# A change to a kernel

A Trainium2 kernel in raw Bass. Each change is traced through the code before it is run; then its result is given, and at the end why.

## The inputs

From the reference program:

~~~python
D_MODEL = 1024
BATCH = 1
SEQ = 512
DEPTH = 1
CHUNK = 64
N_LEFT_CHUNKS = 8
BAND = (N_LEFT_CHUNKS + 1) * CHUNK
A_HEADS = 8
A_HEAD_DIM = 64
A_WIDTH = A_HEADS * A_HEAD_DIM
REL_CLIP = 256
B_HEADS = 8
B_HEAD_DIM = 64
B_WIDTH = B_HEADS * B_HEAD_DIM
IDX_HEADS = 8
IDX_DIM = 32
TOPK_MAX = 256
Q_BLOCK = 128
ROPE_THETA = 500000.0
ROT_DIM_B = B_HEAD_DIM // 4
ROT_DIM_IDX = IDX_DIM // 4
EPS = 1e-6
NEG = -1e30
SPLIT_SIZES = (
    A_WIDTH, A_WIDTH, A_WIDTH, A_WIDTH,
    B_WIDTH, B_HEAD_DIM, B_HEAD_DIM, B_WIDTH,
    IDX_HEADS * IDX_DIM, IDX_DIM, IDX_HEADS,
    D_MODEL, D_MODEL,
)
IN_WIDTH = sum(SPLIT_SIZES)
DEPTH_2 = 2
N_MIXERS = 2
N_A_LAYERS = (DEPTH_2 + 1) // 2
N_B_LAYERS = DEPTH_2 // 2
HG_HEADS = 6
HG_KDIM = 128
HG_VDIM = 128
HG_CHUNK = 64
HG_F = HG_HEADS * HG_KDIM
HG_V = HG_HEADS * HG_VDIM
MLA_HEADS = 6
MLA_Q_LORA = 384
MLA_KV_LORA = 256
MLA_NOPE = 128
MLA_ROPE = 64
MLA_QK = MLA_NOPE + MLA_ROPE
MLA_VDIM = 128
ROPE_THETA_2 = 10000.0
MIX_W = 768
def setup_inputs(seed=0):
    out = dict(first_inputs(seed))
    for name, value in second_inputs(seed + 1).items():
        if name != "x":
            out[name + "_2"] = value
    return out
def setup_inputs(seed=0):
    import zlib
    import numpy as np
    out = dict(_drawn_inputs(seed))
    spreads = {}
    factors = {'norm_gain': 3.452,
     'b_merge': 8.0,
     'rel_bias': 5.569,
     'mix_norm_g_2': 3.402,
     'ffn_norm_g_2': 2.84,
     'mem_norm_g_2': 8.0,
     'mem_q_norm_g_2': 8.0,
     'mem_k_norm_g_2': 8.0,
     'conv_b_2': 2.913,
     'hg_lb_logits_2': 2.902,
     'hg_out_norm_g_2': 4.622,
     'mla_qa_norm_g_2': 8.0,
     'mla_kva_norm_g_2': 8.0,
     'mla_q_norm_g_2': 8.0,
     'mla_k_norm_g_2': 8.0}
    for name, (base, spread) in spreads.items():
        noise = np.random.default_rng([zlib.crc32(name.encode()), seed]).standard_normal(out[name].shape)
        drawn = base * np.exp(spread * noise) if base else spread * noise
        out[name] = __import__('jax').numpy.asarray(drawn.astype(out[name].dtype))
    for name, factor in factors.items():
        out[name] = (out[name] * factor).astype(out[name].dtype)
    return out
~~~

## The kernel

This version passes the check below. Parts that the changes do not touch are left out, as marked.

~~~python
import itertools
from contextlib import ExitStack
import numpy as np
import concourse.bass as bass
from concourse import mybir
F32 = mybir.dt.float32
F32R = mybir.dt.float32r
I32 = mybir.dt.int32
I8 = mybir.dt.int8
ALU = mybir.AluOpType
ACT = mybir.ActivationFunctionType
P = 128
TOK = 512
# ... lines 14 to 22 left out
DH = 64
NHEAD = 8
IDXH = 8
IDXD = 32
# ... lines 27 to 31 left out
RING = 4
# ... lines 33 to 46 left out
        self.slabs, self.banks, self.kts, self.empties = slabs, banks, kts, empties
        self.done = slabs[-1] + 1
    def bank(self, t=0):
        return PLACE[self.banks[t]]
def plan_stream():
    jobs, emptied, place, before, n, u, at_ = {}, [], [], [], 0, 0, 0
    count = {"act": 0, "dve": 0}
    latest = {}
    def add(name, nslab, nbank, kts, who, among=(0, 1, 2, 3)):
# ... lines 56 to 58 left out
        for _ in range(nbank):
# ... lines 60 to 62 left out
            at_ = at_ % len(among) + 1
# ... lines 64 to 77 left out
    at_ = 0
    for k in range(KD):
        add(f"za{k}", 1, 1, KD, "act", (2, 4))
    at_ = 0
# ... lines 82 to 99 left out
    at_ = 0
# ... lines 101 to 104 left out
    at_ = 0
# ... lines 106 to 128 left out
    at_ = 0
    add("uv0", 1, NT, 2, "act", (3, 2, 0, 1))
    at_ = 0
    add("uv1", 1, NT, 2, "act", (0, 1, 4, 3))
    at_ = 0
    ffn(1)
    return jobs, emptied, place, before, n
JOBS, EMPTIED, PLACE, BEFORE, NSLAB = plan_stream()
# ... lines 137 to 157 left out
HEADS, GROUPS = plan_heads()
# ... lines 159 to 177 left out
def build(nc, stream, xt_in, memt_in, pars, convp, consts, rope_tabs, toep, masks8, resets, cz_in, pos_in, out):
    with ExitStack() as ctx:
        BASE = 16512
        KB = 1024
        def at(name, shape, kb, dt=F32):
            return nc.alloc_sbuf_tensor_at(name, shape, dt, offset=BASE + int(kb * KB))
        def bank(name):
            return ctx.enter_context(nc.psum_tensor(name, [P, TOK], F32))
        def sem(name):
            return ctx.enter_context(nc.semaphore(name))
# ... lines 188 to 193 left out
        CONST = at("CONST", [P, 7, P], 80)
        IDENT, ONES, BONES, ROTB, ROTI, ROTM, CHB = (CONST[:, i, :] for i in range(7))
# ... lines 196 to 204 left out
        TMP = at("TMP", [P, 2, TOK], 110)
        ST = at("ST", [P, 32], 114)
        NR = at("NR", [P, NT, 1], 114.25)
        HR = at("HR", [P, 2, 24, 1], 114.375)
        KS = at("KS", [P, 1, NT], 114.625)
        MX8 = at("MX8", [P, 8], 114.75)
        A0 = 115
        QA = at("QA", [P, 4, TOK], A0 + 0)
# ... lines 213 to 218 left out
        IQ = at("IQ", [P, 2, TOK], A0 + 48)
        IK = at("IK", [P, TOK], A0 + 52)
        COSI = at("COSI", [P, TOK], A0 + 54)
        SINI = at("SINI", [P, TOK], A0 + 56)
        KBT = at("KBT", [P, TOK], A0 + 58)
        COSB = at("COSB", [P, TOK], A0 + 60)
        SINB = at("SINB", [P, TOK], A0 + 62)
        PT2 = at("PT2", [P, 2, TOK], A0 + 60)
        VB = at("VB", [P, NT, DH], A0 + 64)
# ... lines 228 to 233 stand in the diff
        KAS = at("KAS", [P, NHEAD, TOK], A0 + 0, F32R)
        KAL = at("KAL", [P, NHEAD, TOK], A0 + 71, F32R)
        KBH = at("KBH", [P, TOK], A0 + 56, F32R)
        KBL = at("KBL", [P, TOK], A0 + 90, F32R)
# ... lines 238 to 247 left out
        ROOT0 = at("ROOT0", [P, TOK], A0 + 88)
# ... lines 249 to 253 left out
        HB = at("HB", [P, HG, TOK], A0 + 0)
# ... lines 255 to 270 left out
        QN = at("QN", [P, MLH, TOK], A0 + 0)
        KN = at("KN", [P, MLH, TOK], A0 + 16)
# ... lines 273 to 303 left out
        HALF = [slice(0, DH), slice(DH, P)]
# ... lines 305 to 308 left out
        SC = [bank(f"SC{i}") for i in range(2)]
        TB = bank("TB")
        OB = bank("OB")
        DB = [DBS[:, i, :] for i in range(4)] + [TB[:, :]]
        RB = [TB, OB]
        RH = [RS, SB[:, 1, :]]
# ... lines 315 to 337 left out
        raw_in = [sem(f"raw_in{i}") for i in range(RING)]
# ... lines 339 to 342 left out
        slab_used = sem("slab_used")
        act_emptied = sem("act_emptied")
# ... lines 345 to 350 left out
        tabs_in = sem("tabs_in")
# ... lines 352 to 393 left out
        x_again = sem("x_again")
        rscaled = sem("rscaled")
        root_sq = sem("root_sq")
        sum_made = sem("sum_made")
# ... lines 398 to 406 stand in the diff
        ilog_done = sem("ilog_done")
        irelu_done = sem("irelu_done")
        iacc_done = sem("iacc_done")
        qk_done = sem("qk_done")
# ... lines 411 to 458 left out
        dve_chain = sem("dve_chain")
# ... lines 460 to 522 left out
        def steps_l():
            for j in range(0, MLH, 2):
                for i in range(NT):
                    for e in range(2):
# ... lines 527 to 529 left out
                        yield dict(rq=HR[:, GROUPS["qn"][0] % 2, c, :],
                                   both=HR[:, GROUPS["qn"][0] % 2, c - e:c - e + 2, 0], qk=[(QN[:, h, P * i:P * i + P], KN[:, h, 0:w]),
# ... lines 532 to 566 left out
        def _(sp):
            sp.dma_start(RAW[:, 0, :], stream[0]).then_inc(raw_in[0], 16)
            for k in range(0, KD, 2):
                sp.dma_start(X[:, k, :], xt_in[k]).then_inc(x_in[k], 16)
            sp.dma_start(RAW[:, 1, :], stream[1]).then_inc(raw_in[1], 16)
            sp.dma_start(CONST[:, :, :], consts).then_inc(consts_in, 16)
            for j in range(2, RING):
                sp.dma_start(RAW[:, j, :], stream[j]).then_inc(raw_in[j], 16)
            for i, t in enumerate((COSI, SINI, COSB, SINB)):
                sp.dma_start(t[:, :], rope_tabs[i]).then_inc(tabs_in, 16)
            sp.dma_start(CZ[:, :], cz_in).then_inc(tabs_in, 16)
            sp.dma_start(CW[:, :, :, :], convp).then_inc(tabs_in, 16)
            def load(j, n):
                sp.wait_ge(lo_done, n - RING + 1)
                sp.dma_start(RAW[:, j, :], stream[n]).then_inc(raw_in[j], 16)
            def loads(first, end):
                a, b = -(-first // RING), end // RING
                for n in range(first, a * RING):
                    load(n % RING, n)
                with sp.Fori(a, b) as it:
                    for j in range(RING):
                        sp.wait_ge(lo_done, it * RING + (j - RING + 1))
                        sp.dma_start(RAW[:, j, :], stream[bass.ds(it * RING + j, 1)].rearrange("o p n -> (o p) n")
                                     ).then_inc(raw_in[j], 16)
                for n in range(b * RING, end):
                    load(n % RING, n)
# ... lines 593 to 600 stand in the diff
                load(n % RING, n)
            sp.wait_ge(roped, 9)
            sp.wait_ge(act_emptied, EMPTIED[JOBS["uqr0"].banks[1]][1])
            swap(QRT, QR[:, 0:2, :], qr_turned[0])
            load((n + 1) % RING, n + 1)
            sp.wait_ge(act_emptied, EMPTIED[JOBS["uqr1"].banks[0]][1])
            swap(QRT2, QR[:, 2, :], qr_turned[1])
            loads(n + 2, NSLAB)
            for m in range(KD):
                sp.wait_ge(dve_emptied, EMPTIED[JOBS[f"dn1{m}"].banks[0]][1])
                sp.dma_start(out[m], X[:, m, :]).then_inc(out_done, 16)
            sp.wait_ge(out_done, 16 * KD)
        @block.gpsimd
        def _(pool):
# ... lines 615 to 619 left out
            def lows(first, end):
                a, b = -(-first // RING), end // RING
                if b <= a:
                    for n in range(first, end):
                        low(n % RING, n)
                    return
                for n in range(first, a * RING):
                    low(n % RING, n)
                with pool.Fori(a, b) as it:
                    for j in range(RING):
                        low(j, it * RING + j)
                for n in range(b * RING, end):
                    low(n % RING, n)
            def low_in_halves(n):
                a, b = slice(0, SLAB // 2), slice(SLAB // 2, SLAB)
                pool.wait_ge(hi_half, HALVED.index(n) + 1)
                nc.gpsimd.tensor_tensor(WL[:, n % SPLIT, a], RAW[:, n % RING, a], WH[:, n % SPLIT, a].bitcast(F32),
                                        ALU.subtract).then_inc(lo_half, 1)
                pool.wait_ge(hi_done, n + 1)
# ... lines 639 to 644 stand in the diff
                pool.wait_ge(qa_high, p + 1)
                nc.gpsimd.tensor_tensor(QAL[:, p, :], QA[:, p, :], QS[:, 2 * p, :].bitcast(F32),
                                        ALU.subtract).then_inc(qa_low, 1)
            def key_rest(p):
# ... lines 649 to 651 left out
            n = JOBS["qa3"].done
            lows(2, n)
            for p in range(4):
                low(n % RING, n)
                n += 1
                query_rest(p)
            low(n % RING, n)
            n += 1
            for p in KEY_ORDER:
                low(n % RING, n)
# ... lines 662 to 664 left out
            pool.wait_ge(roped, 4)
# ... lines 666 to 713 left out
        def _(pe):
            mm = nc.tensor.matmul
            def wait_empty(u):
                if BEFORE[u] is not None:
                    who, c = EMPTIED[BEFORE[u]]
                    pe.wait_ge(act_emptied if who == "act" else dve_emptied, c)
# ... lines 720 to 722 left out
            def feature_tiles(name, hi, lo, n=TOK, xready=None, inputs=None):
# ... lines 724 to 727 left out
                for k in range(job.kts):
# ... lines 729 to 741 left out
                    if k % 8 == 7 or k == job.kts - 1:
                        last.then_inc(slab_used, 1)
# ... lines 744 to 747 left out
            def packed_tiles(name, operands, part=None):
# ... lines 749 to 752 left out
                for a, (hi, lo) in enumerate(operands):
                    wait_empty(job.banks[a])
# ... lines 755 to 761 left out
                    if a == len(operands) - 1:
                        last.then_inc(slab_used, 1)
# ... lines 764 to 769 left out
            def token_tiles(name, hi, lo, n, tiles=NT, xready=None, part=None):
                job = JOBS[name]
                per = job.kts // len(job.slabs)
                for j, sl in enumerate(job.slabs):
                    s = sl % SPLIT
                    for kk in range(per):
# ... lines 776 to 782 left out
                        for t in range(tiles):
                            if k == 0:
                                wait_empty(job.banks[t])
# ... lines 786 to 792 left out
                        if kk == per - 1:
                            last.then_inc(slab_used, 1)
# ... lines 795 to 810 left out
            def norm_sum(q, n=TOK):
                pe.wait_ge(acc_done, ACC[q] + (KD - 1 if q in SQB else 1))
                if q == 3:
                    sum_cols(SC[0][:, 4:8], TMP[:, 1, 0:n], ONES[:, 0:1]).then_inc(ss_done, 1)
                else:
                    sum_cols(SC[0], PB[:, 0 if q in SQB else 2, 0:n], ONES[:, 0:1]).then_inc(ss_done, 1)
            def norm_spread(q, n=TOK):
                pe.wait_ge(rs_ready, rooted(q) + 1)
                if q == 3:
                    spread(OB, TMP[:, 0, 0:n]).then_inc(rs_spread, 1)
                else:
                    spread(SC[1], RS[:, 0:n]).then_inc(rs_spread, 1)
            def attention(seg, banks_read, beside=None, pieces=lambda k: 2 * (k >= 2), third=(), turned=()):
# ... lines 824 to 836 left out
                for k in range(n + 3 + late):
                    if k < n:
# ... lines 839 to 858 left out
                        for a, s in ([(a, s) for s in pair for a in parts] if pair[0]["kind"] == "m1" else itertools.product(parts, pair)):
                            last = mm(s["score"][:, 0:s["w"]], *s["qk"][a], start=(a == 0), stop=(a == len(s["qk"]) - 1))
# ... lines 861 to 870 left out
                    if 2 <= k < n + 2:
# ... lines 872 to 875 left out
                        for wait in turned if k == 2 else ():
                            pe.wait_ge(*wait)
                        for e, s in enumerate(pair):
                            pe.wait_ge(nrm_done, s["g"] + 1)
# ... lines 880 to 890 stand in the diff
                q0, names, m, nt = GROUPS[group]
                bank_, c0 = SUMS_AT[group]
                idxs = HEADS[names[a]][1]
                c = c0 + m * nt * a
                o, idx = bank_[:, c:c + m * nt], idxs[part]
                mat = BONES[:, 0:P:DH] if m == 2 else ONES[:, 0:1]
                sq = (TMP[:, int(names[a][2]) % 2, :] if group[:2] == "ho" else square_at(idx))[:, 0:P * nt]
                pe.wait_ge(hs_sq, idx + 1)
                if group == "qn":
                    o = bank_[:, c0 + 8 * (a // 2) + (a % 2) * (part == 0):c0 + 8 * (a // 2) + 8]
                    mat = BONES[:, 0:P:DH] if part else mat
                    sum_cols(o, sq, mat, part == 1 and a == 0, part == 0 and a == MLH - 1, 2).then_inc(hs_ss, 1)
                else:
                    sum_cols(o, sq, mat, part == 0, part == len(idxs) - 1).then_inc(hs_ss, 1)
            def head_spread(name, bank_=None):
# ... lines 906 to 911 left out
                src = HB[:, int(name[2]), :] if group[:2] == "ho" else RH[q % 2]
                if group == "mk":
                    c = slice(MEM * (q % 2), MEM * (q % 2) + MEM)
                    bank_, src = (SC[1], OB)[q // 2][:, c], RH[q // 2][:, c]
                spread(bank_ if bank_ is not None else (SC[1], OB)[q % 2], src[:, 0:n]).then_inc(hs_rb, 1)
            pe.wait_ge(zeros_set, 1)
            for _ in range(4):
                mm(OB[:, :], PT[:, 0, 0:P], PT[:, 0, :], start=True, stop=True)
            feature_job("vbiw", xh, xl, xready=0)
            feature_job("iq0", xh, xl)
            pe.wait_ge(consts_in, 16)
            for k, _ in enumerate(feature_tiles("iq1", xh, xl)):
                if k == 6:
                    norm_sum(0)
                    pe.wait_ge(*emptied("vbiw"))
                    for t in range(NT):
                        last = nc.tensor.transpose(TB[:, 128 * t:128 * t + 72], SQ[0:72, 1, P * t:P * t + P],
                                                   IDENT[0:72, 0:72])
                    last.then_inc(vb_turned, 1)
# ... lines 931 to 947 stand in the diff
                        r = slice(IDXD * h, IDXD * h + IDXD)
                        mm(LOGIT[h][:, 0:P * (i + 1)], IQ[r, four, P * i:P * i + P], IK[r, 0:P * (i + 1)],
                           start=True, stop=True).then_inc(ilog_done, 1)
                        n += 1
# ... lines 952 to 957 left out
            pe.wait_ge(*emptied("ka3", dve_emptied))
            pe.wait_ge(*emptied("va"))
            gates = itertools.chain(*(feature_tiles(k, xh, xl) for k in [f"za{k}" for k in range(KD)] + ["zb0"]))
            attention(segments["ab"], [], gates, lambda k: 2 if k < 32 else 1, turned=[emptied("gb3"), (roped, 8)])
# ... lines 962 to 1060 left out
            def output_spread(a):
                pe.wait_ge(*((ho_out, 4), (ho_out, 5), emptied("hg4", dve_emptied), (lv_cp, 59), (lv_cp, 60), (ho_out, 6))[a])
# ... lines 1063 to 1068 left out
            for h in range(HG):
                tiles = GATE_AT.get(h, [1, 2, 3, 4, 5, 7, 7, 8])
                for l in range(10):
                    if l:
                        level(h, l)
                    if h and l == 6:
                        if h == 1:
                            pe.wait_ge(*emptied("hg0", dve_emptied))
# ... lines 1077 to 1232 left out
        def _(act):
            A = nc.scalar.activation
            split_next = [0]
            def high(n, turn=0, turns=0):
                if n >= SPLIT:
                    act.wait_ge(slab_used, turn * turns + (n - SPLIT + 1))
                act.wait_ge(raw_in[n % RING], turn * (16 * turns // RING) + 16 * (n // RING + 1))
                if n in HALVED:
                    A(WH[:, n % SPLIT, 0:SLAB // 2], RAW[:, n % RING, 0:SLAB // 2], ACT.Copy).then_inc(hi_half, 1)
                    A(WH[:, n % SPLIT, SLAB // 2:], RAW[:, n % RING, SLAB // 2:], ACT.Copy).then_inc(hi_done, 1)
                else:
                    A(WH[:, n % SPLIT, :], RAW[:, n % RING, :], ACT.Copy).then_inc(hi_done, 1)
            def split_past(name):
                while split_next[0] < JOBS[name].done + SPLIT:
                    high(split_next[0])
                    split_next[0] += 1
# ... lines 1249 to 1252 left out
            def job_ready(name):
                split_past(name)
                act.wait_ge(slab_used, JOBS[name].done)
            def evac(name, dst, func=ACT.Copy, t=0, width=TOK, **kw):
                job_ready(name)
                A(dst, DB[JOBS[name].bank(t)][:, 0:width], func, **kw).then_inc(act_emptied, 1)
            def norm_squares(ni, src, ready, n=TOK, tiles=range(KD)):
                for k in tiles:
# ... lines 1261 to 1263 left out
                    A(SQ[:, k % 2, 0:n] if k else PB[:, 0, 0:n], src(k), ACT.Square).then_inc(sq_done, 1)
# ... lines 1265 to 1273 left out
            def late_tile(k, dk, b, gain, final=None):
# ... lines 1275 to 1281 left out
                A(flat(X[:, dk, :]), DB[b][:, :], ACT.Copy).then_inc(x_back, 1)
            def head_square(idx, src, n=TOK):
# ... lines 1284 to 1289 left out
                A(square_at(idx)[:, 0:n], src, ACT.Square).then_inc(hs_sq, 1)
# ... lines 1291 to 1299 left out
            def attention(seg, after=None, ending=None, outputs=False):
                n = len(seg)
                def high_out(pair):
                    for s in pair:
                        if s["last"]:
                            act.wait_ge(pv_done, s["g"] // 2 + 1)
                            A(YH1[:, s["grp"] + 6 * (s["kind"] == "m1"), :], s["bank"][:, :], ACT.Copy).then_inc(o_high, 1)
                for k in range(n + 1):
# ... lines 1308 to 1319 left out
                    if k >= 1:
# ... lines 1321 to 1326 left out
                        A(pt, tb, ACT.Copy).then_inc(pt_done, 1)
# ... lines 1328 to 1345 left out
            split_past("vbiw")
            norm_squares(0, lambda k: X[:, k, :], lambda k: None, tiles=(4, 5))
            split_past("iq0")
            norm_squares(0, lambda k: X[:, k, :], lambda k: None, tiles=(6, 7))
            job_ready("vbiw")
            act.wait_ge(acc_done, ACC[0] + KD - 1)
# ... lines 1352 to 1357 stand in the diff
            turned = TB[:, :].rearrange("p (t n) -> p t n", n=P)
            act.wait_ge(col_ready, 1)
            for t in range(NT):
                A(IW[:, t, :], turned[:, t, DH:DH + IDXH], ACT.Identity, scale=ST[:, 20 + t:21 + t])
# ... lines 1362 to 1374 stand in the diff
            def first_key_high(p):
                act.wait_ge(dve_emptied, EMPTIED[JOBS[f"ka{p}"].banks[0]][1])
                A(key_high(p, 0), KA[:, p, :], ACT.Copy).then_inc(ka_high, 1)
            def rows_to(out, src, done):
                act.dma_start(out.bitcast(F32), src.bitcast(F32)).then_inc(done, 16)
            low_half, high_half = HALF
            even, odd = slice(0, NHEAD, 2), slice(1, NHEAD, 2)
            split_past("qa0")
            split_past("qa1")
            act.wait_ge(xl_done, KD)
            n = 0
            for i in range(1, NT):
                w = P * (i + 1)
                for h in range(IDXH):
# ... lines 1389 to 1404 left out
                    if n in (4, 8):
                        split_past(f"qa{n // 4 + 1}")
                    elif n % 4 == 0:
                        split_past(f"ka{n // 4 - 3}")
# ... lines 1409 to 1414 stand in the diff
                first_key_high(p)
            while split_next[0] < JOBS["va"].done + SPLIT - 1:
                if split_next[0] == JOBS["va"].done:
                    act.wait_ge(ka_low, 2)
# ... lines 1419 to 1422 left out
            for t in range(NT):
                if t < NT - 1:
                    act.wait_ge(va_part, t + 1)
                else:
                    split_past("va")
                A(VA[:, t, :], DB[JOBS["va"].bank(t)][:, :], ACT.Identity, scale=NR[:, t, :]).then_inc(act_emptied, 1)
            act.wait_ge(ka_low, 4)
            for k in range(4):
                if k < 2:
                    for half in HALF:
                        rows_to((KAS, KAL)[k][half, odd, :], (KAS, KAL)[k][high_half, even, :], ka_moved)
                evac(f"qb{k}", QB[:, k, :], scale=DH ** -0.5)
# ... lines 1435 to 1437 left out
            def turn_rows(h):
                for to, at_ in ((DH * h, DH * h + 8), (DH * h + 8, DH * h)):
                    act.dma_start(QBT[to:to + 8, :, :], QB[at_:at_ + 8, :, :]).then_inc(qb_turned, 16)
            act.wait_ge(turn_clear, 1)
            act.wait_ge(act_emptied, EMPTIED[JOBS["qb3"].banks[0]][1])
# ... lines 1443 to 1447 left out
            def query_high(p):
                act.wait_ge(roped, 5 + p)
                for e, r in enumerate(HALF):
                    A(QS[r, 2 * p + e, :], QB[r, p, :], ACT.Copy).then_inc(qs_high, 1)
# ... lines 1452 to 1457 left out
            def next_bias(s):
                done, at_ = divmod(s["g"] // 2 - 5, 4)
# ... lines 1460 to 1467 left out
            act.wait_ge(act_emptied, EMPTIED[JOBS["za7"].banks[0]][1])
# ... lines 1469 to 1496 left out
            def memory_values(l):
                job_ready(f"mv{l}")
                for t in range(2):
                    A(MVT[l][:, t, :], DB[JOBS[f"mv{l}"].bank(t)][:, 0:MEM], ACT.Identity, scale=ST[:, 28 + t:29 + t]
                      ).then_inc(act_emptied, 1)
            def memory_squares(l):
                for k in range(2):
                    act.wait_ge(dve_emptied, EMPTIED[JOBS[f"mk{l}{k}"].banks[0]][1])
# ... lines 1505 to 1519 left out
            act.wait_ge(act_emptied, EMPTIED[JOBS["qm01"].banks[0]][1])
            for k in range(2):
                head_square(HEADS[f"qm0{k}"][1][0], QM[:, k, :])
            for k in range(HG):
# ... lines 1524 to 1530 left out
                A(HK[:, k, :], b[:, :], ACT.Sigmoid, scale=-1.0).then_inc(act_emptied, 1)
                if k in (1, 2):
                    A(QMS0[HALF[k - 1], k - 1:4:2, :], QM[HALF[k - 1], :, :], ACT.Copy).then_inc(qm0_high, 1)
                if k in (3, 4):
                    act.wait_ge(hs_done, HEADS["mk01"][0] + 1)
                    for half in (HALF[k - 3], HALF[4 - k]):
                        A(MKH0[half, k - 3:4:2, :], MKT[0][HALF[k - 3], :, :], ACT.Copy).then_inc(mk0_high, 1)
            for k in range(HG):
                if k == 4:
                    split_past("hq0")
                act.wait_ge(act_emptied, EMPTIED[JOBS[f"hf{k}"].banks[0]][1])
                A(HB[:, k, :], HB[:, k, :], ACT.Ln, scale=LBC[:, 30 + k:31 + k], bias=LBC[:, 24 + k:25 + k]).then_inc(hf_ln, 1)
            for k in range(HG):
                split_past(f"hq{k}")
                act.wait_ge(rscaled, HG + k + 1)
                A(HQ[:, k, :], DB[JOBS[f"hq{k}"].bank()], ACT.Silu).then_inc(act_emptied, 1)
            def values(k, tiles=range(NT)):
                for t in tiles:
                    A(HV[:, t, 384 * k:384 * k + 384], DB[JOBS[f"hv{k}"].bank(t)][:, 0:384], ACT.Identity,
                      scale=ST[:, 24 + t:25 + t]).then_inc(act_emptied, 1)
            def next_slab(s):
# ... lines 1552 to 1556 left out
                if s["g"] % 2 and k == 3:
                    act.wait_ge(slab_used, JOBS["hv0"].done)
# ... lines 1559 to 1624 left out
            def tail(l, ni):
# ... lines 1626 to 1631 left out
                with act.Fori(0, FF // 2) as it:
                    for jj in range(2):
# ... lines 1634 to 1642 left out
                        act.wait_ge(dve_emptied, it * 4 + (EMPTIED[u0 + 2 * jj][1]))
# ... lines 1644 to 1659 left out
            def evacuated(name, t=0):
                act.wait_ge(act_emptied, EMPTIED[JOBS[name].banks[t]][1])
# ... lines 1662 to 1677 left out
            for h in range(3):
                act.wait_ge(ukn_part, h + 1)
                A(KN[:, h, :], DB[JOBS["ukn0"].bank(h)], ACT.Copy).then_inc(act_emptied, 1)
# ... lines 1681 to 1690 left out
            for e, r in enumerate(HALF):
                for half in (r, HALF[1 - e]):
                    A(MKH1[half, e:4:2, :], MKT[1][r, :, :], ACT.Copy).then_inc(mk_high, 1)
            evac("qm11", QM1[:, 1, :])
            evacuated("qm11")
            for p in range(2):
                for e, r in enumerate(HALF):
                    A(QMS1[p][r, e, :], QM1[r, p, :], ACT.Copy).then_inc(qm_high, 1)
            for k in range(2):
                head_square(HEADS[f"qm1{k}"][1][0], QM1[:, k, :])
            def key_factors(*heads):
                for h in heads:
                    q = spread_of(f"kn{h}")
                    act.wait_ge(hs_rb, q - 1)
                    A(RH[q % 2].rearrange("p (t n) -> p t n", n=P) if q % 2 else RS[:, :].rearrange("p (t n) -> p t n", n=P),
                      HR[:, GROUPS["kn"][0] % 2, NT * h:NT * h + NT, :].broadcast_to([P, NT, P]), ACT.Copy).then_inc(hs_bc, 1)
            for k in range(3):
# ... lines 1708 to 1710 left out
                A(QR[:, k, :], b[:, :], ACT.Identity, scale=col("qn", 1)).then_inc(act_emptied, 1)
            def rope_high(k):
                act.wait_ge(roped, 10 + k)
                for e, r in enumerate(HALF):
                    A(QRS[2 * k + e][r, :], QR[r, k, :], ACT.Copy).then_inc(qr_high, 1)
            def keys_high(k):
                for h in (2 * k, 2 * k + 1):
                    act.wait_ge(hs_done, HEADS[f"kn{h}"][0] + 1)
                    A(KRH[:, h, :], KRD[:, h, :], ACT.Copy).then_inc(kr_high, 1)
# ... lines 1720 to 1740 left out
            def head_values(k):
                act.wait_ge(slab_used, JOBS[f"uv{k}"].done)
                for t in range(NT):
                    A(MV[:, t, 384 * k:384 * k + 384], DB[JOBS[f"uv{k}"].bank(t)][:, 0:384], ACT.Identity,
                      scale=VSCALE[:, t:t + 1]).then_inc(act_emptied, 1)
# ... lines 1746 to 1761 left out
        def _(dve):
            V = nc.vector
            chain = [0]
            def link(ins):
                chain[0] += 1
                ins.then_inc(dve_chain, 1)
                dve.wait_ge(dve_chain, chain[0])
# ... lines 1769 to 1780 left out
            def first_scaled(name):
                dve.wait_ge(slab_used, JOBS[name].done)
                b = DB[JOBS[name].bank()]
                V.tensor_tensor(b, b, ROOT0[:, :], ALU.mult).then_inc(xscaled, 1)
            def first_out(name, dst, scale=1.0):
                dve.wait_ge(slab_used, JOBS[name].done)
                V.scalar_tensor_tensor(dst, DB[JOBS[name].bank()], scale, ROOT0[:, :], ALU.mult, ALU.mult).then_inc(dve_emptied, 1)
            def split_out(hi, lo, src, signal=None):
                link(V.tensor_copy(hi, src))
                last = V.tensor_tensor(lo, src, hi.bitcast(F32), ALU.subtract)
                if signal is None:
# ... lines 1792 to 1804 stand in the diff
                                       ).then_inc(dve_emptied, 1)
                if not isinstance(k, int) or k:
                    dve.wait_ge(squared, k)
                for bank_, sq in sums:
                    last = V.tensor_tensor(bank_[:, :], bank_[:, :], sq[:, b % 2, :], ALU.add)
# ... lines 1810 to 1815 left out
            def head_copy(group, a, dst):
                g, names, m, nt = GROUPS[group]
                w = m * nt
                c = slice(w * a, w * a + w)
                V.tensor_copy(dst[:, 0:P * nt].rearrange("p (t n) -> p t n", n=P // m),
                              HR[:, g % 2, c, :].broadcast_to([P, w, P // m])).then_inc(hs_bc, 1)
            def head_root(name, n=TOK):
                q = spread_of(name)
                dve.wait_ge(hs_rb, q - q % 2 + 2 if name[:2] == "mk" else q + 1)
                if name[:2] == "mk":
                    return (SC[1], OB)[q // 2][:, MEM * (q % 2):MEM * (q % 2) + MEM]
                return (SC[1], OB)[q % 2][:, 0:n]
            def group_out(s):
                dve.wait_ge(pv_done, s["g"] // 2 + 1)
                p, src = s["grp"], s["bank"][:, :]
                if s["kind"] in "ab":
# ... lines 1832 to 1834 left out
                    src = TMP[:, 0, :]
# ... lines 1836 to 1838 left out
                else:
                    t = p + 6 * (s["kind"] == "m1")
                    dve.wait_ge(o_high, LATENT_OUT[t] - 10)
                    V.tensor_tensor(YL1[:, t, :], src, YH1[:, t, :].bitcast(F32), ALU.subtract).then_inc(o_out, 1)
# ... lines 1843 to 1846 left out
                V.tensor_tensor(low, src, hi[:, t, :].bitcast(F32), ALU.subtract).then_inc(o_out, 1)
                if src is not s["bank"]:
                    dve.wait_ge(o_out, s["group"] + 1)
            def attention(seg, beside=None, keep=False, between=None):
# ... lines 1851 to 1861 left out
                for k in range(n + 4 + late):
# ... lines 1863 to 1866 left out
                    if k < n:
# ... lines 1868 to 1878 left out
                        if "rq" in s:
                            dve.wait_ge(score_read, s["g"] + 1 - SCALED0)
                            least = ST[:, s["g"] % 4 - 1:s["g"] % 4 + 1]
                            V.scalar_tensor_tensor(least, least, -1.0, s["both"], ALU.mult, ALU.mult).then_inc(bm_done, 2)
# ... lines 1883 to 1919 left out
            link(V.tensor_tensor(mx, lg[0], lg[1], ALU.max))
            link(V.tensor_tensor(mx, mx, lg[2], ALU.max))
            for j in range(2):
                link(V.tensor_tensor(LBC[:, 6 * j:6 * j + 6], lg[j], mx, ALU.subtract))
# ... lines 1924 to 1929 stand in the diff
            link(V.reciprocal(mx, mx))
            link(V.tensor_tensor(lb, LBC[:, 0:6], mx, ALU.mult))
            link(V.tensor_scalar(om, lb, -1.0, 1.0, ALU.mult, ALU.add))
            c1, c2 = COLS["final_gain"][0], COLS["mix0"][0]
            link(V.tensor_tensor(GAINQK, col("qn"), col("kn"), ALU.mult))
            for l in range(2):
# ... lines 1936 to 1951 stand in the diff
                w = P * (i + 1)
                sc = MB[:, off:off + w]
                for h in range(IDXH):
                    dve.wait_ge(irelu_done, n + 1)
# ... lines 1956 to 1962 left out
                    if n in (4, 8):
                        first_out(f"qa{n // 4 + 1}", QA[:, n // 4 + 1, :], DH ** -0.5)
                    elif n % 4 == 0:
                        first_out(f"ka{n // 4 - 3}", KA[:, n // 4 - 3, :])
# ... lines 1967 to 1989 left out
            def gates_scaled(k):
                if k and k % 4 == 0:
                    first_scaled(f"za{k // 4 - 1}")
                if k == 0:
                    dve.wait_ge(kb_high, 1)
                    V.tensor_tensor(KBL[:, :], KBT[:, :], KBH[:, :].bitcast(F32), ALU.subtract).then_inc(kb_low, 1)
# ... lines 1996 to 2003 left out
            for k in range(KD):
                first_scaled(f"zb{k}")
                j = JOBS[f"pab{k}"]
                dve.wait_ge(slab_used, j.done)
                dve.wait_ge(za_gate, k + 1)
                V.tensor_tensor(TMP[:, 0, :], DB[j.bank()][:, :], ZA[:, k, :], ALU.mult).then_inc(dve_emptied, 1)
                dve.wait_ge(act_emptied, EMPTIED[JOBS[f"zb{k}"].banks[0]][1])
                V.tensor_tensor(TMP[:, 1, :], DB[j.bank(1)][:, :], SQ[:, k % 2, :], ALU.mult).then_inc(dve_emptied, 1)
                dve.wait_ge(dve_emptied, EMPTIED[j.banks[1]][1])
# ... lines 2013 to 2020 left out
            for k in range(KD):
                j = JOBS[f"o1_{k}"]
                dve.wait_ge(slab_used, j.done)
# ... lines 2024 to 2041 left out
            V.tensor_copy(PB[:, 2, :], TB[:, :]).then_inc(acc_done, 1)
            V.tensor_copy(TMP[:, 1, :], OB[:, :]).then_inc(acc_done, 1)
            def memory_keys(l):
                for k in range(2):
                    j = JOBS[f"mk{l}{k}"]
                    dve.wait_ge(slab_used, j.done)
# ... lines 2048 to 2057 left out
            for src, dst in ((24, RS), (20, TMP[:, 0, :])):
                V.tensor_copy(dst[:, 0:TOK].rearrange("p (t n) -> p t n", n=P),
                              ST[:, src:src + 4].rearrange("p (t o) -> p t o", o=1).broadcast_to([P, NT, P])).then_inc(rs_ready, 1)
# ... lines 2061 to 2070 left out
            def root_scaled(name):
                dve.wait_ge(slab_used, JOBS[name].done)
# ... lines 2073 to 2403 left out
def host_layout(inputs):
# ... lines 2405 to 2408 left out
    qa, ka, va, ga, qb, kb, vb, gb, iq, ik, iw, za, zb = (w_in[:, o[i]:o[i + 1]] for i in range(13))
# ... lines 2410 to 2497 left out
        for half in range(2):
# ... lines 2499 to 2501 left out
    def rotation(head, rot, sign):
        m, half = np.zeros((P, P), np.float32), rot // 2
# ... lines 2504 to 2513 left out
    def rope_table(head, rot):
        half = rot // 2
# ... lines 2516 to 2525 left out
    at_ = 256 + np.minimum(part - c_ + TOK - P, 256)
# ... lines 2527 to 2551 left out
~~~

## The check

Each version is built for the chip and then run in the instruction-level simulator with its race detector on. The run must end, and the outputs must be finite and agree with the reference within bounds. A version can fail by a data race, a semaphore race, a deadlock, NaN or inf, wrong values, a read of memory that it has not written, or a refusal by the build. The simulator fills memory that was never written with NaN and refuses most reads of bytes that still belong to an earlier tile. The race detector takes semaphore waits and drains, with what follows from them, as order. Queue order serves between TensorE's matmuls and transposes, except in the row-tile case below; on another engine it does not order a compute instruction's write after an earlier compute instruction's read, whatever the distance. It also counts as data races, when nothing orders them, two engines on one PSUM bank and 32-partition quadrant, reads included; two matmuls from different row tiles of one tiling mode into one bank and quadrant; and two Pool instructions in which different Q7 cores both read or both write the same 16 partitions, the cores being counted from each operand's start partition. A wait on an engine's compute instruction covers its earlier compute instructions. Most reads of SBUF or PSUM bytes last written under another tensor's name are refused, padding included.

## Change 1, to the kernel above

~~~diff
--- before.py
+++ after.py
@@ -228,6 +228,8 @@
         IW = at("IW", [P, NT, IDXH], A0 + 65)
         MB = at("MB", [P, 1152], A0 + 66)
         ZA = at("ZA", [P, KD, TOK], A0 + 71)
+        IXT = at("IXT", [P, 4, TOK], A0 + 71)
+        IQT, IKT, KBTT = IXT[:, 0:2, :], IXT[0:IDXD, 2, :], IXT[0:DH, 3, :]
         QBT = at("QBT", [P, 4, TOK], 100)
         QS = at("QS", [P, NHEAD, TOK], 0, F32R)
         QAL = at("QAL", [P, 4, TOK], A0 + 0, F32R)
@@ -398,9 +400,16 @@
         x_back = sem("x_back")
         squared = sem("squared")
         scaled = sem("scaled")
-        rot_done = sem("rot_done")
         turn_clear = sem("turn_clear")
         qb_turned = sem("qb_turned")
+        ix_clear = sem("ix_clear")
+        iq_turned = [sem(f"iq_turned{i}") for i in range(2)]
+        ik_turned = sem("ik_turned")
+        kb_turned = sem("kb_turned")
+        ik_made = sem("ik_made")
+        ik_spread = sem("ik_spread")
+        kb_made = sem("kb_made")
+        kb_spread = sem("kb_spread")
         kp_turned = sem("kp_turned")
         qr_turned = [sem(f"qr_turned{i}") for i in range(2)]
         roped = sem("roped")
@@ -593,8 +602,23 @@
             def swap(out, src, done):
                 for to, at_ in TURNED:
                     sp.dma_start(out[to:to + 32], src[at_:at_ + 32]).then_inc(done, 16)
+            def turn(out, src, step, half, done):
+                for at_ in range(0, src.shape[0], step):
+                    for a, b in ((at_, at_ + half), (at_ + half, at_)):
+                        sp.dma_start(out[a:a + half], src[b:b + half]).then_inc(done, 16)
+            for n in range(RING, 2 * RING):
+                load(n % RING, n)
+            sp.wait_ge(ix_clear, 1)
+            sp.wait_ge(act_emptied, EMPTIED[JOBS["iq0"].banks[0]][1])
+            turn(IQT[:, 0, :], IQ[:, 0, :], IDXD, IDXD // 8, iq_turned[0])
+            sp.wait_ge(ik_made, 1)
+            turn(IKT, IK[0:IDXD, :], IDXD, IDXD // 8, ik_turned)
+            sp.wait_ge(act_emptied, EMPTIED[JOBS["iq1"].banks[0]][1])
+            turn(IQT[:, 1, :], IQ[:, 1, :], IDXD, IDXD // 8, iq_turned[1])
+            sp.wait_ge(act_emptied, EMPTIED[JOBS["ikb"].banks[0]][1])
+            turn(KBTT, KBT[0:DH, :], DH, DH // 8, kb_turned)
             n = JOBS["uqn0"].slabs[0]
-            loads(RING, n)
+            loads(2 * RING, n)
             sp.wait_ge(gain_done, 1)
             swap(KPT, KPR, kp_turned)
             for n in range(n, n + 4):
@@ -639,6 +663,7 @@
                 nc.gpsimd.tensor_tensor(WL[:, n % SPLIT, b], RAW[:, n % RING, b], WH[:, n % SPLIT, b].bitcast(F32),
                                         ALU.subtract).then_inc(lo_done, 1)
             s0 = JOBS["hg0"].slabs[0]
+            nc.gpsimd.memset(IXT[:, :, :], 0.0).then_inc(ix_clear, 1)
             pool.wait_ge(lo_done, 1)
             low_in_halves(1)
             def query_rest(p):
@@ -880,11 +905,6 @@
                             for t in range(s["w"] // P):
                                 last = nc.tensor.transpose(tb[:, e, P * t:P * t + P], PROB[s["g"] % 4][:, P * t:P * t + P], IDENT)
                         last.then_inc(tr_done, 1)
-            def rotate(r, mat, src, ready):
-                pe.wait_ge(*ready)
-                if r >= 2:
-                    pe.wait_ge(roped, r - 1)
-                mm(RB[r % 2][:, :], mat, src, start=True, stop=True).then_inc(rot_done, 1)
             def emptied(name, by=act_emptied, t=-1):
                 return by, EMPTIED[JOBS[name].banks[t]][1]
             def head_sum(group, a, part=0):
@@ -931,17 +951,15 @@
             norm_spread(0)
             feature_job("ikb", xh, xl)
             pe.wait_ge(vb_turned, 2)
-            rotate(0, ROTI, IQ[:, 0, :], emptied("iq0"))
-            rotate(1, ROTI, IQ[:, 1, :], emptied("iq1"))
             feature_job("qa0", xh, xl)
-            rotate(2, ROTI, IK[:, :], emptied("ikb"))
-            rotate(3, ROTB, KBT[:, :], emptied("ikb"))
             feature_job("qa1", xh, xl)
             n = 0
             fill = ["qa2", "qa3", "ka0", "ka1", "ka2", "ka3"]
-            pe.wait_ge(roped, 4)
+            pe.wait_ge(ik_spread, 3)
             for i in range(1, NT):
                 for four in range(IDXH // 4):
+                    if i == 1:
+                        pe.wait_ge(roped, 2 + four)
                     if n:
                         pe.wait_ge(irelu_done, n)
                     for h in range(4):
@@ -1352,6 +1370,7 @@
             A(SQ[0:72, 1, :], DB[JOBS["vbiw"].bank()][0:72, :], ACT.Copy).then_inc(act_emptied, 1)
             norm_std(0)
             evac("iq0", IQ[:, 0, :])
+            split_past("iq1")
             act.wait_ge(lb_e, 1)
             A(LBC[:, 0:18], LBC[:, 0:18], ACT.Exp).then_inc(lb_e, 1)
             act.wait_ge(vb_turned, 1)
@@ -1362,13 +1381,15 @@
                 last = A(VB[:, t, :], turned[:, t, 0:DH], ACT.Identity, scale=NR[:, t, :])
             last.then_inc(vb_turned, 1)
             evac("iq1", IQ[:, 1, :])
-            job_ready("ikb")
+            act.wait_ge(slab_used, JOBS["ikb"].done)
             both = DB[JOBS["ikb"].bank()]
-            for a in range(P // IDXD):
-                A(IK[IDXD * a:IDXD * a + IDXD, :], both[DH:DH + IDXD, :], ACT.Copy)
-            for half in HALF:
-                last = A(KBT[half, :], both[0:DH, :], ACT.Copy)
-            last.then_inc(act_emptied, 1)
+            A(IK[0:IDXD, :], both[DH:DH + IDXD, :], ACT.Copy).then_inc(ik_made, 1)
+            A(KBT[0:DH, :], both[0:DH, :], ACT.Copy).then_inc(act_emptied, 1)
+            split_past("ikb")
+            split_past("qa0")
+            act.wait_ge(roped, 2)
+            for a in range(1, P // IDXD):
+                A(IK[IDXD * a:IDXD * a + IDXD, :], IK[0:IDXD, :], ACT.Copy).then_inc(ik_spread, 1)
             def first_query_high(p):
                 act.wait_ge(dve_emptied, EMPTIED[JOBS[f"qa{p}"].banks[0]][1])
                 A(QS[:, 2 * p, :], QA[:, p, :], ACT.Copy).then_inc(qa_high, 1)
@@ -1409,6 +1430,8 @@
             act.wait_ge(roped, 4)
             for p in range(2):
                 act.dma_start(TP[:, p, :, :], toep[p]).then_inc(toep_in[p], 16)
+            A(KBT[DH:P, :], KBT[0:DH, :], ACT.Copy).then_inc(kb_spread, 1)
+            act.wait_ge(kb_spread, 1)
             A(KBH[:, :], KBT[:, :], ACT.Copy).then_inc(kb_high, 1)
             act.wait_ge(qa_in, 48)
             for p in KEY_ORDER[:2]:
@@ -1792,13 +1815,13 @@
                     link(last)
                 else:
                     last.then_inc(signal, 1)
-            def rope(r, x, cos, sin, turned, ready):
+            def rope(r, x, cos, sin, turned, ready, rows=slice(0, P)):
                 dve.wait_ge(*ready)
                 if r:
                     dve.wait_ge(roped, r)
-                link(V.tensor_tensor(TMP[:, 0, :], turned, sin, ALU.mult))
+                link(V.tensor_tensor(TMP[rows, 0, :], turned, sin, ALU.mult))
                 link(V.tensor_tensor(x, x, cos, ALU.mult))
-                V.tensor_tensor(x, x, TMP[:, 0, :], ALU.add).then_inc(roped, 1)
+                V.tensor_tensor(x, x, TMP[rows, 0, :], ALU.add).then_inc(roped, 1)
             def late_low(k, dk, b, gain, sums=((SC[1], SQ),)):
                 dve.wait_ge(x_back, k + 1)
                 V.scalar_tensor_tensor(flat(XL[:, dk, :]), DB[b], gain, flat(XH[:, dk, :]).bitcast(F32), ALU.mult, ALU.subtract
@@ -1924,6 +1947,13 @@
             V.tensor_tensor(LBC[:, 12:18], lg[2], mx, ALU.subtract).then_inc(lb_e, 1)
             link(V.tensor_copy(ROOT0[:, :], SC[1][:, :]))
             V.tensor_scalar(ST[:, 20:24], NR[:, :, 0], float(IDXH ** -0.5 * IDXD ** -0.5), None, ALU.mult).then_inc(col_ready, 1)
+            dve.wait_ge(tabs_in, 16 * 6)
+            for table in (COSI, SINI, COSB, SINB):
+                link(V.tensor_tensor(table[:, :], table[:, :], ROOT0[:, :], ALU.mult))
+            ik, kb = slice(0, IDXD), slice(0, DH)
+            rope(0, IQ[:, 0, :], COSI[:, :], SINI[:, :], IQT[:, 0, :], (iq_turned[0], 16 * 8))
+            rope(1, IK[ik, :], COSI[ik, :], SINI[ik, :], IKT, (ik_turned, 16 * 2), ik)
+            first_out("qa0", QA[:, 0, :], DH ** -0.5)
             dve.wait_ge(lb_e, 2)
             link(V.tensor_tensor(mx, LBC[:, 0:6], LBC[:, 6:12], ALU.add))
             link(V.tensor_tensor(mx, mx, LBC[:, 12:18], ALU.add))
@@ -1936,16 +1966,8 @@
                 link(V.tensor_tensor(GAINM[l], col(f"mq{l}"), col(f"mk{l}"), ALU.mult))
             link(V.tensor_tensor(GAIN2, PAR[:, c1:c1 + KD], PAR[:, c2:c2 + KD], ALU.mult))
             V.tensor_scalar(mx, om, float(P ** -0.5), None, ALU.mult).then_inc(lb_done, 1)
-            dve.wait_ge(tabs_in, 16 * 6)
-            for table in (COSI, SINI):
-                link(V.tensor_tensor(table[:, :], table[:, :], ROOT0[:, :], ALU.mult))
-            rope(0, IQ[:, 0, :], COSI[:, :], SINI[:, :], TB[:, :], (rot_done, 1))
-            rope(1, IQ[:, 1, :], COSI[:, :], SINI[:, :], OB[:, :], (rot_done, 2))
-            for table in (COSB, SINB):
-                link(V.tensor_tensor(table[:, :], table[:, :], ROOT0[:, :], ALU.mult))
-            first_out("qa0", QA[:, 0, :], DH ** -0.5)
-            rope(2, IK[:, :], COSI[:, :], SINI[:, :], TB[:, :], (rot_done, 3))
-            rope(3, KBT[:, :], COSB[:, :], SINB[:, :], OB[:, :], (rot_done, 4))
+            rope(2, IQ[:, 1, :], COSI[:, :], SINI[:, :], IQT[:, 1, :], (iq_turned[1], 16 * 8))
+            rope(3, KBT[kb, :], COSB[kb, :], SINB[kb, :], KBTT, (kb_turned, 16 * 2), kb)
             first_out("qa1", QA[:, 1, :], DH ** -0.5)
             n, off = 0, 0
             for i in range(1, NT):
~~~

### Trace

1. Hunks in diff order.
   - IXT [P,4,TOK] at A0+71, with views IQT, IKT and KBTT.
   - `rot_done` leaves. ix_clear, iq_turned[2], ik_turned, kb_turned, ik_made, ik_spread, kb_made and kb_spread arrive.
   - SP: slabs 4..7 load first, then four `turn` groups, then `loads(2 * RING, n)`.
   - Pool: memset of IXT.
   - PE: `rotate` and its four calls leave. `roped, 4` becomes ik_spread 3 plus roped 2 and 3.
   - ACT: split_past moves, IK is made in rows 0:32 and spread later, and KBT is made in rows 0:64 and spread later.
   - DVE: rope gains `rows`. Order becomes tables, IQ0, IK, qa0, lb work, IQ1, KBT.

2. Space. IXT holds 4*512*4 = 8192 bytes per partition, A0+71 to A0+79. ZA and KAL span A0+71 to A0+87, so the top address does not grow. MB ends at A0+66+4.5 = A0+70.5, and ROOT0 starts at A0+88. Neither overlaps.

3. Who writes IXT before it is read? Pool memsets all four slots under the name IXT, SP waits ix_clear 1, and the DMAs write through IXT views. Rows outside the swaps are read as the memset's zeros. DVE reaches them through iq_turned, ik_turned or kb_turned, each issued after the ix_clear wait. Closed.

4. DMA counts. `turn(IQT[:, 0, :], ..., 32, 4)`: at_ = 0, 32, 64, 96, two DMAs each, 8*16 = 128, matching `16 * 8`. The last pair is rows 96..99 and 100..103. IK: at_ = 0 only, 2*16 = 32. KBT: shape[0] = 64, step 64, half 8, one pair, 32. Each group has its own semaphore and is awaited at its full count, so partial increments of a neighbour cannot satisfy it. The Trainium skill, "DMA: Bandwidth & Descriptors", says only the full increment means landed data.

5. Are the swapped rows right? ROT_DIM_IDX = 32//4 = 8, half 4. ROT_DIM_B = 16, half 8. Sign: the old matrices had a `sign` argument, a plain swap has none. QB is already turned by bare DMA, rows DH*h to +8 exchanged, and the only B tables are COSB and SINB. `rope_table(head, rot)` takes no sign, so a signed sine for B means a signed sine for the index table too. The table body is left out; the printed signatures support equality.

6. Does SP stall the ring? The first jobs are one slab each: vbiw 0, iq0 1, iq1 2, ikb 3, qa0 4, qa1 5. Slab 7 needs lo_done 4. Then SP waits on iq0's evacuation, ik_made, iq1's and ikb's evacuations, and ix_clear. For ACT to produce these it needs slab_used up to 4, hence slabs 0..3, all loaded. Taking SPLIT as 2 (its value is not printed), split_past("iq1") issues high(4) after slab_used 3. `split_past("ikb")` issues high(5), and split_past("qa0") issues high(6) after slab_used 5. With SPLIT 3 the last is high(7), still loaded, and all the copies SP awaits precede these splits. No cycle. `loads(8, n)` starts with a = 2 and leaves no gap after 7.

7. Can `split_past("iq1")` before `lb_e, 1` hang? It needs iq1's matmuls to finish. At k == 6 these wait acc_done and the vbiw evacuation, and ACT has already issued that. No lb_e stands in PE's path. Closed.

8. ACT then waits roped 2. DVE needs tabs_in 96 (four tables, CZ, CW: six DMAs issued early), iq_turned[0] and ik_turned. The latter needs ik_made, which precedes the wait. ROOT0 needs the spread, which PE issues before ikb. DVE's qa0 waits slab_used 5: slab 4's high copy is already issued, and PE's `vb_turned, 2` comes earlier on ACT than ikb. Then lb_e 2 is already satisfied by the Exp. rope(2) needs the iq1 turn, which depends on nothing in DVE. No circle.

9. IK's ordering. ACT writes rows 0:32 and raises ik_made; SP reads them; DVE's in-place rope waits ik_turned 32, so both the ACT write and the DMA read are past. ACT reads rows 0:32 after roped 2 and writes rows 32, 64 and 96 upward. PE waits ik_spread 3, then roped 2 for four = 0 and roped 3 for four = 1. IQ[:,0] is final at roped 1, IK at 2, IQ[:,1] at 3. The numbering matches.

10. KBT: `act_emptied` on the second copy covers the earlier read of the same bank by the IK copy. SP waits it, turns, and rope(3) waits kb_turned 32. ACT waits roped 4, copies rows 0:64 to 64:128, waits kb_spread 1, then makes KBH. KBH overlays SINI at A0+56, whose last reader is rope(2), before roped 4. KBL follows kb_high. Closed.

11. DVE operands: rope(1) and rope(3) use TMP, tables, x and turned rows all starting at partition 0, so quadrants agree. `link` waits after each of the first two operations, and the next rope waits `roped, r`, covering reuse of TMP. COSB and SINB are scaled once, all 128 rows, as QB later needs. dve_emptied order stays qa0 then qa1.

12. The removed `roped, 4` on PE. TB and OB had been read by ropes; none reads them now. ACT's last read of TB ends in vb_turned 2, awaited by PE. SC[1] is copied to ROOT0 before roped 1. Logit banks are therefore free under roped 2. However, ACT's relu outputs may now begin before rope(3) ends, and their buffer is in the left-out lines. If it were TMP or IXT it would race; nothing printed shows that.

13. Later writers at A0+71. KAL's lows come from key_rest, whose wait is left out. The first key highs, on which lows depend by subtraction, are issued after ACT's `roped, 4`, which follows all IXT reads. ZA comes much later. QA's early write at A0+0 does not touch IXT. DMA transfers into IXT complete before the ropes.

14. Balance. Counts, slots, the ring and the alias lifetimes all close on printed lines. The riskiest new access is rope(3)'s read of IXT slot 3 against the reuse by KAL, closed by `act.wait_ge(roped, 4)` ahead of the key highs. The residue is the unprinted relu buffer. The forecast is that the version passes.

Verdict before the run: it passes the check (chance of passing: 80 in 100).

### Result

The version passed the check. It also gave the right result on a Trainium2 chip.

## Why change 1 passed

A near version failed with a data race:

~~~text
RaceCondition: Single-core race (core 0)
READ(COSI_80) without proper synchronization with prior op WRITE(COSI_80) that updates tabs_in to 16, but this READ only waited on tabs_in >= 0. The prior op is SDMA packets on HWDGE queue of SP (qSPDynamicHW) engines 0,1,2,3,4,5,6,7,8,9,10,11,12,13,14,15 (#9 on engine 0).
Prior Instruction I-182 :  SP DMACopy out=[dt.float32@COSI_80_set:[[512, 128], [1, 512]]] in=[dt.float32@in_rope_dram_set:[[512, 128], [1, 512]]] queue=qSPDynamicHW mode=Copy oob_is_err=True cce_op=AluOpType.bypass single_packet=False ant_dge_precooked=True  update:S[tabs_in]+=16
[cut]
~~~

From that version to this one:

~~~diff
--- before.py
+++ after.py
@@ -1948,4 +1948,5 @@
             link(V.tensor_copy(ROOT0[:, :], SC[1][:, :]))
             V.tensor_scalar(ST[:, 20:24], NR[:, :, 0], float(IDXH ** -0.5 * IDXD ** -0.5), None, ALU.mult).then_inc(col_ready, 1)
+            dve.wait_ge(tabs_in, 16 * 6)
             for table in (COSI, SINI, COSB, SINB):
                 link(V.tensor_tensor(table[:, :], table[:, :], ROOT0[:, :], ALU.mult))
~~~

The change moves the table scaling up. `for table in (COSI, SINI, COSB, SINB):` now comes right after the write that raises `col_ready`, with only the wait on `tabs_in` between them. Each `link(V.tensor_tensor(table[:, :], table[:, :], ROOT0[:, :], ALU.mult))` rewrites in place what an SP DMA brought. The line that keeps this right is `dve.wait_ge(tabs_in, 16 * 6)`, which moved up with the loop.

The near version lacks only that line. Its message reports a read of `COSI_80` against I-182, the SP DMA that takes `tabs_in` to 16, with the reader having waited on `tabs_in >= 0`. The message does not name the reader; it is likely the first scaling instruction. The `ROOT0` dependency orders the statistics, not the rope tables. The waits inside `rope` come after the scaling.

Six DMAs raise `tabs_in`: four tables, `CZ` and `CW`, 96 in all. The wait for 96 is the total, so no later DMA's increments can stand in for a table's. The rule comes from the message and from the Trainium skill, "DMA: Bandwidth & Descriptors": data has landed only when the full increment has arrived, and DMAs sharing a semaphore can fill each other's count. What the near version would do on a chip is not run.

The trace in hindsight. The forecast was right. Step 8 holds the deciding wait: "DVE needs tabs_in 96 (four tables, CZ, CW: six DMAs issued early)", recounted as 6 * 16 = 96. It used the wait to look for a deadlock, not as protection for the table reads, and step 14 named `rope(3)` and `KAL` as the riskiest place instead. Two side remarks are false, though the conclusions they serve hold. Step 8 says that the iq1 turn "depends on nothing in DVE", but SP waits for `evac("iq1", IQ[:, 1, :])`, which stands on ACT after the waits on `lb_e` 1 and `col_ready` 1, both raised by DVE; there is no circle because DVE issues those writes before the ropes. Step 6 says that all the copies SP awaits precede the splits, but `split_past("iq1")` comes before the copies of iq1 and ikb; it is harmless because SP loads slabs 4 to 7 before its waits for those copies. Step 5 rested on the left-out table bodies, step 6 on an assumed `SPLIT`, step 12 on unprinted relu buffers, and step 13 on the hidden wait in `key_rest`. The pass settles these doubts for the simulator, and the right result on the chip agrees with it.

To carry over. When a loop that reads tables loaded by DMAs in flight together on one semaphore is moved earlier, check that the wait for their full count moves with it and covers every one of those DMAs.
